# A change to a kernel

A Trainium2 kernel in raw Bass. Each change is traced through the code before it is run; then its result is given, and at the end why.

## The inputs

From the reference program:

~~~python
D_MODEL = 2048
BATCH = 1
SEQ = 512
DEPTH = 1
DEC_BATCH = 1
DEC_SEQ = 32
PAST_LEN = 512
CHUNK = 64
MIX_WIDTH = D_MODEL
A_DK = 64
A_DV = 2 * A_DK
A_HEADS = (MIX_WIDTH // 2) // A_DV
B_DH = 64
B_HEADS = (MIX_WIDTH // 2) // B_DH
B_KV_HEADS = B_HEADS // 4
B_GROUP = B_HEADS // B_KV_HEADS
WINDOW = 128
WINDOW_CHUNKS = WINDOW // CHUNK
D_FF = ((11 * D_MODEL // 4) + 127) // 128 * 128
CONV_W = 3
Q_BLOCK = 128
EPS = 1e-6
NEG = -1e30
A_QW = A_HEADS * 2 * A_DK
A_KW = A_HEADS * 2 * A_DK
A_VW = A_HEADS * A_DV
B_QW = B_HEADS * B_DH
B_KW = B_KV_HEADS * B_DH
B_VW = B_KV_HEADS * B_DH
IN_WIDTH = A_QW + A_KW + A_VW + B_QW + B_KW + B_VW
IN_SPLITS = [A_QW, A_QW + A_KW, A_QW + A_KW + A_VW, A_QW + A_KW + A_VW + B_QW,
             A_QW + A_KW + A_VW + B_QW + B_KW]
kernel_name = 'hybrid_diffattn_sinkswa_convffn_stream'
~~~

The reference program's inputs, by name, type and shape:

~~~text
x_prompt: float32 [1, 512, 2048]
x_sample: float32 [1, 32, 2048]
cache_a_k: float32 [1, 1, 512, 8, 128]
cache_a_v: float32 [1, 1, 512, 8, 128]
cache_b_k: float32 [1, 1, 128, 4, 64]
cache_b_v: float32 [1, 1, 128, 4, 64]
state_conv: float32 [1, 1, 2, 11264]
c_prompt: float32 [1, 2048]
c_sample: float32 [1, 2048]
w_mod: float32 [1, 2048, 12288]
b_mod: float32 [1, 12288]
g_attn: float32 [1, 2048]
w_in: float32 [1, 2048, 4608]
lambda_q1: float32 [1, 64]
lambda_k1: float32 [1, 64]
lambda_q2: float32 [1, 64]
lambda_k2: float32 [1, 64]
subln_g: float32 [1, 128]
sinks: float32 [1, 16]
w_out: float32 [1, 2048, 2048]
g_ffn: float32 [1, 2048]
w_up: float32 [1, 2048, 11264]
conv_w: float32 [1, 3, 11264]
conv_b: float32 [1, 11264]
w_down: float32 [1, 5632, 2048]
g_final: float32 [2048]
~~~

## The kernel

This version passes the check below. Parts that the changes do not touch are left out, as marked.

~~~python
from contextlib import ExitStack
import concourse.bass as bass
from concourse import mybir
F32 = mybir.dt.float32
F32R = mybir.dt.float32r
ALU = mybir.AluOpType
ACT = mybir.ActivationFunctionType
AX = mybir.AxisListType
P = 128
D = 2048
KT = D // P
TP, TS = 512, 32
T = TP + TS
QT = TP // P
H0 = T // 2
HALF = [(0, H0), (H0, T - H0)]
PIECES = [[(0, H0, 0)], [(H0, TP - H0, 0), (TP, TS, 1)]]
BLK = 8
CW = BLK * P
NR = 4
NW = 4
PAST = 512
CHUNK = 64
A_HEADS, A_DK, A_DV = 8, 64, 128
# ... lines 25 to 28 left out
FT = DFF // P
# ... lines 30 to 32 left out
LAMBDA_INIT = 0.2
NEG_LARGE = -2.0 ** 110
LOWEST = -3.0e38
# ... lines 36 to 45 stand in the diff
EK = CW // EG
EPG = KT // EK
EC = E_GROUPS * EPG
# ... lines 49 to 60 left out
TURNS = [(h, i) for h in range(A_HEADS) for i in range(6)]
# ... lines 62 to 78 left out
    for hf in range(ZH):
# ... lines 80 to 121 left out
for _k, (_hf, _p, _n, _t, _x) in enumerate(SLOTS):
    if _k and SLOTS[_k - 1][3] is not None and has_out(SLOTS[_k - 1][3]):
# ... lines 124 to 126 left out
USE6 = {x: n + 1 for n, x in enumerate(BANK6)}
OUTS = [t for t in range(len(TURNS)) if has_out(t)]
OUT_COUNT = {t: n + 1 for n, t in enumerate(OUTS)}
OUT_A = {t: n + 1 for n, t in enumerate([t for t in OUTS if is_a(t)])}
OUT_B = {t: n + 1 for n, t in enumerate([t for t in OUTS if not is_a(t)])}
def prev_out(k, back):
    t = SLOTS[k - back][3] if k >= back else None
    return t if t is not None and has_out(t) else None
# ... lines 135 to 149 stand in the diff
        x, qi = SLABS[c // 2]
        return 2 if x == "q" and qi >= A_HEADS else 1
    return 4 if c % 2 else 1
LOADED = {}
_count = [0] * NR
for _r, _x in enumerate(STREAM):
    _count[_r % NR] += 16 * (chunk_dmas(_x[1]) if _x[0] == "w" else 1)
    LOADED[_x] = _count[_r % NR]
FFN_RAW = list(_count)
FC0 = ZH + OH
SC0 = EC + FC0
assert len(STREAM) % NR == FC0 % NR == EC % NR == 0
# ... lines 162 to 165 left out
def build(nc, A, O):
    w_in, w_out, w_mod = A["w_in"][0], A["w_out"][0], A["w_mod"][0]
# ... lines 168 to 170 left out
    with ctx:
        def on(stack, name, shape, dt=F32):
            return stack.enter_context(nc.sbuf_tensor(name, shape, dt))
        def sem(name):
            return ctx.enter_context(nc.semaphore(name))
        w_raw = [on(ctx, f"w_raw{i}", [P, CW]) for i in range(NR)]
        w_hi = [on(ctx, f"w_hi{i}", [P, CW], F32R) for i in range(NW)]
        w_lo = [on(ctx, f"w_lo{i}", [P, CW], F32R) for i in range(NW)]
        cols = on(ctx, "cols", [P, 9, P])
        mod = on(ctx, "mod", [P, MOD_TILES, 2])
        cs = on(ctx, "cs", [P, KT, 2])
        ident = on(ctx, "ident", [P, P])
        ones = on(ctx, "ones", [P, P])
# ... lines 184 to 187 left out
        CT, BT, GT, CONV_W, CONV_B, STATE = 0, 1, 2, 3, 6, 7
# ... lines 189 to 196 left out
        xT = on(st0, "xT", [P, KT, T])
# ... lines 198 to 214 left out
        scores = [on(st1, f"scores{i}", [P, 1024]) for i in range(2)]
        probsT = on(st1, "probsT", [P, 512])
        o_raw = on(st1, "o_raw", [P, P])
# ... lines 218 to 223 stand in the diff
        gsub = on(st1, "gsub", [P, P])
        st1.close()
        st2 = ExitStack()
        x1 = on(st2, "x1", [P, KT, T])
        st3 = st2
        ext = [on(st3, f"ext{i}", [P, TP + 2 * (TS + 2)]) for i in range(2)]
        cv = [on(st3, f"cv{i}", [P, T + 2]) for i in range(2)]
        n2_st = ExitStack()
        n2 = [on(n2_st, f"n2_{x}", [P, T]) for x in ("sq", "acc", "rstd")]
# ... lines 233 to 242 left out
        G = [bank(0), bank(1)]
        S = [bank(2, 2), bank(4, 2)]
        B6, B7 = bank(6), bank(7)
        ld_x, ld_rows, ld_small, scratch_out = sem("ld_x"), sem("ld_rows"), sem("ld_small"), sem("scratch_out")
        ld_c, c_hi, c_lo = sem("ld_c"), sem("c_hi"), sem("c_lo")
        e_ev, e_t, e_tev = sem("e_ev"), sem("e_t"), sem("e_tev")
        sq_mul, sq_add = sem("sq_mul"), sem("sq_add")
        ld_raw = [sem(f"ld_raw{i}") for i in range(NR)]
        consts, rows_t, rows_ev, cs_ok = sem("consts"), sem("rows_t"), sem("rows_ev"), sem("cs_ok")
# ... lines 252 to 257 stand in the diff
        g_done, g_free = sem("g_done"), sem("g_free")
        lam_dot, lam_exp, small_ok = sem("lam_dot"), sem("lam_exp"), sem("small_ok")
        tab_ok = sem("tab_ok")
        t_score, t_ttr, t_exp, t_comb = sem("t_score"), sem("t_ttr"), sem("t_exp"), sem("t_comb")
        b6_done, b6_free = sem("b6_done"), sem("b6_free")
        t_pv, t_o, t_rstd, t_on_a, t_on_b = sem("t_pv"), sem("t_o"), sem("t_rstd"), sem("t_on_a"), sem("t_on_b")
        t_ot, t_otev = sem("t_ot"), sem("t_otev")
        st_k, st_v, ld_pk, ld_pv = sem("st_k"), sem("st_v"), sem("ld_pk"), sem("ld_pv")
        xr = [sem(f"xr{i}") for i in range(4)]
        u_done, u_ev, c_gate, c_val, c_silu, y_mul, y_hi_ok, y_ok = (
            sem(x) for x in ("u_done", "u_ev", "c_gate", "c_val", "c_silu", "y_mul", "y_hi_ok", "y_ok"))
        d_done, d_ev = sem("d_done"), sem("d_ev")
        f_mul, f_t, f_eva, f_evd, store = sem("f_mul"), sem("f_t"), sem("f_eva"), sem("f_evd"), sem("store")
        uc_t, uc_ev = sem("uc_t"), sem("uc_ev")
        ld_sub, st_win, st_conv = sem("ld_sub"), sem("st_win"), sem("st_conv")
        ext_ok, cv_ok = sem("ext_ok"), sem("cv_ok")
        block = ctx.enter_context(nc.Block())
        def w_in_cols(s):
# ... lines 276 to 279 left out
            if x == "q":
                head = 2 * B_GROUP * m + (i - A_HEADS) % 4
                return [(base + B_DH * head, B_DH), (base + B_DH * (head + B_GROUP), B_DH)]
            return [(base + B_HEADS * B_DH + (256 if x == "v" else 0) + P * m, P)]
        @block.sync
        def _(sp):
            for r, x in enumerate(STREAM):
                slot = r % NR
                if r == SUM_AT + 2:
                    sp.wait_ge(xt_ev, KT)
                    sp.dma_start(scratch.rearrange("k p t -> p k t"), xT[:, :, :]).then_inc(scratch_out, 16)
                if r >= NR:
                    old = STREAM[r - NR]
# ... lines 293 to 299 stand in the diff
                    sp.dma_start(w_raw[slot][:, :].rearrange("p (k n) -> p k n", n=EG),
# ... lines 301 to 309 stand in the diff
                    for c0, n in w_in_cols(s):
                        src = w_in[1024 * half:1024 * half + 1024, c0:c0 + n]
                        sp.dma_start(dst[:, :, at:at + n], src.rearrange("(k p) n -> p k n", p=P)
                                     ).then_inc(ld_raw[slot], 16)
                        at += n
                else:
                    n, half = (x[1] - ZH) // 2, x[1] % 2
                    if half == 0:
                        sp.dma_start(dst, w_out[0:1024, P * n:P * n + P].rearrange("(k p) n -> p k n", p=P)
                                     ).then_inc(ld_raw[slot], 16)
                    else:
                        for u in range(2):
                            for m in range(2):
                                r0 = 1024 + 512 * m + 256 * u
                                src = w_out[r0:r0 + 256, P * n:P * n + P]
                                sp.dma_start(dst[64 * u:64 * u + 64, 4 * m:4 * m + 4, :],
                                             src.rearrange("(i p) n -> p i n", p=64)
                                             ).then_inc(ld_raw[slot], 16)
            def up(c, nth, j, k, base):
                slot = c % NR
                sp.wait_ge(s_lo, nth - NR + 1)
                sp.dma_start(w_raw[slot][:, :].rearrange("p (k n) -> p k n", n=P),
                             w_up[1024 * k:1024 * k + 1024, bass.ds(base + P * j, P)]
                             .rearrange("(k p) n -> p k n", p=P)).then_inc(ld_raw[slot], 16)
            def down(c, nth, g, n0_):
                slot = c % NR
                sp.wait_ge(s_lo, nth - NR + 1)
                sp.dma_start(w_raw[slot][:, :].rearrange("p (k n) -> p k n", n=256),
                             w_down[bass.ds(g * (GRP * P), GRP * P), P * n0_:P * n0_ + 256]
                             .rearrange("(k p) n -> p k n", p=P)).then_inc(ld_raw[slot], 16)
            for j in range(GRP):
                for n in range(4):
                    up(4 * j + n, SC0 + 4 * j + n, j, n % 2, DFF * (n // 2))
            with sp.Fori(0, NG - 1) as i:
# ... lines 344 to 350 left out
            for q in range(4):
                sp.wait_ge(f_eva, 2 * (q + 1))
                sp.wait_ge(f_evd, 2 * (q + 1))
# ... lines 354 to 357 left out
            sp.wait_ge(store, 16 * 8)
        @block.gpsimd
        def _(pool):
            own = [0]
            def step(ins):
                own[0] += 1
                ins.then_inc(pool_own, 1)
                pool.wait_ge(pool_own, own[0])
            pool.memset(ones[:, :], 1.0).then_inc(consts, 1)
            step(pool.memset(ident[:, :], 0.0))
# ... lines 368 to 372 left out
            pool.tensor_tensor(pair[0:4, :], ident[0:4, 0:2], ident[0:4, 2:4], ALU.add).then_inc(consts, 1)
            for kt in range(KT):
                pool.wait_ge(xt_ev, kt + 1)
                if kt >= 2:
                    pool.wait_ge(sq_add, max(1, kt - 2))
# ... lines 378 to 385 stand in the diff
                if item == "p":
                    return
                if item == "s":
                    lo = 0 if ki < A_HEADS else P - TS
                    for x, b, sm in (("v", v_nat[ki % 2], st_v), ("k", k_nat, st_k)):
                        if ki < A_HEADS:
                            dst = O[f"a{x}_s"][0, 0, :, ki, :]
                        else:
                            m = ki - A_HEADS
                            dst = O[f"b{x}_s"][0, 0, lo:, 2 * m:2 * m + 2, :].rearrange("t h d -> t (h d)")
                        pool.dma_start(dst, b[0:TS, 4 * P:5 * P]).then_inc(sm, 16)
                elif ki < A_HEADS:
                    dst = O[f"a{item}_p"][0, 0, :, ki, :].rearrange("(t p) d -> p t d", p=P)
                    pool.dma_start(dst, buf[:, 0:512].rearrange("p (t d) -> p t d", d=P)).then_inc(sem_, 16)
                else:
                    m = ki - A_HEADS
                    dst = O[f"b{item}_p"][0, 0, :, 2 * m:2 * m + 2, :].rearrange("t h d -> t (h d)")
                    pool.dma_start(dst, buf[:, 384:512]).then_inc(sem_, 16)
            def load_past(which, ki):
                buf, sm = (past_k, ld_pk) if which == "k" else (past_v, ld_pv)
                if ki < A_HEADS:
                    src = A[f"cache_a_{which}"][0, 0, :, ki, :].rearrange("(t p) d -> p t d", p=P)
                    pool.dma_start(buf[:, :].rearrange("p (t d) -> p t d", d=P), src).then_inc(sm, 16)
                else:
                    m = ki - A_HEADS
                    src = A[f"cache_b_{which}"][0, 0, :, 2 * m:2 * m + 2, :].rearrange("t h d -> t (h d)")
                    pool.dma_start(buf[:, 0:P], src).then_inc(sm, 16)
# ... lines 413 to 428 left out
            def table(qi):
# ... lines 430 to 432 left out
                if qi < A_HEADS:
                    pool.tensor_scalar(tab[qi % 2][:, :], tab_a[:, :], slope_a(qi), None, ALU.mult
                                       ).then_inc(tab_ok, 1)
                else:
                    m, i = (qi - A_HEADS) // 4, (qi - A_HEADS) % 4
                    for e in range(2):
                        ins = pool.tensor_scalar(tab[qi % 2][:, 256 * e:256 * e + 256], tab_b[:, :],
                                                 slope_b(8 * m + 4 * e + i), None, ALU.mult)
                    ins.then_inc(tab_ok, 1)
            def rstd(t):
                pool.wait_ge(t_o, OUT_A[t])
                n = pv_blocks(t)[0][0]
# ... lines 445 to 454 stand in the diff
                    table(next_table)
                    next_table += 1
# ... lines 457 to 461 left out
                if pt is not None and TURNS[pt][1] == (5 if is_a(pt) else 3):
                    last_of_kv = pt + 1 == len(TURNS) or kv_of(TURNS[pt + 1][0]) != kv_of(TURNS[pt][0])
                    if last_of_kv and next_pv < 10:
# ... lines 465 to 476 stand in the diff
                pool.dma_start(dst, u_rows[0:2 * FT, r, :]).then_inc(st_conv, 16)
            pool.wait_ge(st_conv, 64)
            pool.wait_ge(st_win, 32)
        @block.scalar
        def _(act):
            own = [0]
            def step(ins):
                own[0] += 1
                ins.then_inc(act_own, 1)
                act.wait_ge(act_own, own[0])
# ... lines 487 to 489 left out
            act.dma_start(rows[0:MOD_TILES, BT, :], tiled(A["b_mod"][0])).then_inc(ld_rows, 16)
# ... lines 491 to 511 left out
            def root(n, dst):
                act.wait_ge(ss_ok, n + 1)
                act.activation(dst, bank(4 if n else 0, 2)[:, 0:T], ACT.Sqrt, bias=eps, scale=1.0 / D).then_inc(sd_ok, 1)
            def affine(n, kt, src, h, scale_row, shift_row):
                act.wait_ge(n_mul, KT * n + kt + 1)
                if kt >= 2:
                    act.wait_ge(x_ok, KT * 2 * n + kt - 1)
                for a, c, g in ((0, TP, 0), (TP, TS, 1)):
                    ins = act.activation(h[:, a:a + c], src[:, a:a + c], ACT.Identity,
                                         bias=mod[:, shift_row + kt, g:g + 1],
                                         scale=mod[:, scale_row + kt, g:g + 1])
                step(ins)
                act.activation(x_hi[:, kt, :], h[:, 0:T], ACT.Copy).then_inc(n_hi, 1)
            def hi(c, raw, count):
                act.wait_ge(ld_raw[raw], count)
                act.activation(w_hi[c % NW][:, :], w_raw[raw][:, :], ACT.Copy).then_inc(s_hi, 1)
            def hi_early(c):
                if c >= NW:
                    act.wait_ge(g_done, 2 * ((c - NW) // 2) + 2)
                else:
                    act.wait_ge(m_used, EC - NW + c + 1)
                hi(c, RAW_OF[("w", c)] % NR, LOADED[("w", c)])
            def group_out(g):
# ... lines 535 to 537 left out
                act.activation(mod_rows[g % 2][0:4, :], bank(7 - g % 2)[0:4, :], ACT.Copy).then_inc(e_ev, 1)
            def scale_shift(kt):
                act.wait_ge(n_mul, kt + 1)
                act.wait_ge(mod_ok, kt // EGT + 1)
# ... lines 542 to 550 stand in the diff
                    act.wait_ge(m_used, e - NW + 1)
                hi(e, e % NR, LOADED[("e", e)])
                if e % EPG == LAG - 1 and e >= EPG:
                    group_out(e // EPG - 1)
                kt = e - X_AT - LAG + 1
                if 0 <= kt < KT:
                    act.wait_ge(xt_t, kt + 1)
                    act.activation(xT[:, kt, :], bank(2 * (kt % 2), 2)[:, 0:T], ACT.Copy).then_inc(xt_ev, 1)
                if e == X_AT:
                    act.wait_ge(lam_dot, 2)
                    act.activation(tiny[:, 4:6], tiny[:, 6:8], ACT.Exp).then_inc(lam_exp, 1)
# ... lines 562 to 570 stand in the diff
            for kt in range(len(NORM_AT), KT):
                scale_shift(kt)
                if kt > len(NORM_AT):
                    h_hi(kt - 1)
            h_hi(KT - 1)
            for k, (hf, part, parts, t, item) in enumerate(SLOTS):
                pt, pp = prev_out(k, 1), prev_out(k, 2)
                if pt is not None and is_a(pt):
                    act.wait_ge(b6_done, USE6[("p", pt)])
                    if pv_blocks(pt)[0][0] == P:
                        n = P * len(pv_blocks(pt)[0][3])
                        act.activation(probsT[:, 0:n], B6[:, 0:n], ACT.Copy).then_inc(b6_free, 1)
                    else:
                        act.activation(probsT[:, 0:P], B6[:, 0:P], ACT.Copy)
# ... lines 585 to 590 stand in the diff
                    ins.then_inc(t_otev, 1)
                if t is not None:
                    act.wait_ge(t_ttr, t + 1)
                    st = stats[:, t % 4, :]
                    for np_, _pc, sc, n, _tc, _e, _q, _k, i in segments(t):
                        n += 0 if is_a(t) else 1
                        sb = scores[t % 2][0:np_, sc:sc + n]
                        ins = act.activation(sb, sb, ACT.Exp, bias=st[0:np_, 4 + i:5 + i],
                                             accum_out=st[0:np_, 8 + i:9 + i])
# ... lines 600 to 605 stand in the diff
                        act.wait_ge(t_otev, len(OUTS) if kt == KT - 1 else OUT_COUNT[4 * (kt - 8) + 51] if kt >= 8
                                    else OUT_COUNT[6 * kt + 5])
                        act.activation(x_hi[:, kt, :], oT[:, kt, :], ACT.Copy).then_inc(n_hi, 1)
                if pt is not None:
                    act.wait_ge(t_pv, OUT_COUNT[pt])
                    act.wait_ge(t_comb, OUT_COUNT[pt])
                    st = stats[:, pt % 4, :]
                    if is_a(pt):
                        n = pv_blocks(pt)[0][0]
                        inv = st[0:n, 12:13]
                        act.activation(o_raw[0:n, :], B7[0:n, 0:P], ACT.Copy, scale=inv)
                        act.activation(square[0:n, :], B7[0:n, 0:P], ACT.Square, scale=inv,
                                       accum_out=st[0:n, 17:18]).then_inc(t_o, 1)
                    else:
                        for o, (n, c, _tok, _b) in enumerate(pv_blocks(pt)):
                            for e in range(2):
                                a = c + 64 * e
                                ins = act.activation(o_norm[0:n, a:a + 64], B7[0:n, a:a + 64], ACT.Copy,
                                                     scale=st[0:n, 12 + 2 * o + e:13 + 2 * o + e])
                        ins.then_inc(t_on_b, 1)
                if item:
                    ki, x = item
                    act.wait_ge(b6_done, USE6[("x", ki, x)])
                    if x == "v":
                        if ki >= 2:
                            act.wait_ge(st_v, 32 * (ki - 1))
                        act.activation(v_nat[ki % 2][:, 0:512], B6[:, :], ACT.Copy).then_inc(b6_free, 1)
                    elif x == "s":
                        if ki:
                            act.wait_ge(st_k, 32 * ki)
                        act.activation(v_nat[ki % 2][0:TS, 4 * P:5 * P], B6[0:TS, 0:P], ACT.Copy)
                        act.activation(k_nat[0:TS, 4 * P:5 * P], B6[0:TS, P:2 * P], ACT.Copy).then_inc(b6_free, 1)
                    elif x == "p":
                        n = 4 * P if ki < A_HEADS else P
                        act.activation(past_kT[:, 0:n], B6[:, 0:n], ACT.Copy).then_inc(b6_free, 1)
# ... lines 641 to 648 stand in the diff
                hi(n, n % NR, count if i is None else i * (LOOP_CHUNKS // NR * 16) + count)
            act.wait_ge(g_done, ZH + OH)
            hi_ffn((0, None))
            hi_ffn((1, None))
            root(1, n2[2][:, :])
            for kt in range(KT):
                affine(1, kt, cv[kt % 2], ext[kt % 2], SC_F, SH_F)
            act.wait_ge(x_ok, 3 * KT)
# ... lines 657 to 711 left out
        def _(dve):
            own = [0]
            def step(ins):
                own[0] += 1
                ins.then_inc(dve_own, 1)
                dve.wait_ge(dve_own, own[0])
# ... lines 718 to 725 left out
            def add_square(kt, x, sq, acc):
# ... lines 727 to 730 left out
                ins = dve.tensor_tensor(acc, acc, sq, ALU.add)
# ... lines 732 to 735 left out
            def scales(row, g_row, count):
                for g in range(2):
                    ins = dve.scalar_tensor_tensor(out=mod[:, row:row + count, g], in0=mod[:, row:row + count, g],
                                                   scalar=1.0, in1=cols[:, GT, g_row:g_row + count],
                                                   op0=ALU.add, op1=ALU.mult)
                ins.then_inc(mod_ok, 1)
# ... lines 742 to 758 left out
            def group_mod(g):
                t0 = early_tile(g)
                dve.wait_ge(e_t, g + 1)
                for st in range(2):
                    ins = dve.tensor_tensor(mod[:, t0:t0 + EGT, st], bank(5)[:, 2 * t0 + st:2 * (t0 + EGT):2],
# ... lines 764 to 768 left out
            def h_lo(kt):
                dve.wait_ge(n_hi, kt + 1)
                dve.tensor_tensor(x_lo[:, kt, :], xT[:, kt, :], x_hi[:, kt, :].bitcast(F32), ALU.subtract
                                  ).then_inc(x_ok, 1)
            for e in range(EC):
# ... lines 774 to 784 left out
                if e == X_AT + 2:
                    dve.wait_ge(lam_exp, 1)
                    step(dve.tensor_tensor(tiny[:, 3:4], tiny[:, 5:6], tiny[:, 4:5], ALU.subtract))
                    step(dve.tensor_scalar(neg_lam, tiny[:, 3:4], -LAMBDA_INIT, None, ALU.add))
                kt = e - X_AT - LAG
                if 1 <= kt < KT:
# ... lines 791 to 793 left out
                    ins = dve.tensor_tensor(n0_acc[:, :], n0_sq[0][:, :] if kt == 1 else n0_acc[:, :],
                                            n0_sq[kt % 2][:, :], ALU.add)
                    ins.then_inc(sq_ok if kt == KT - 1 else sq_add, 1)
                if e == SUM_AT + LAG:
                    dve.wait_ge(sd_ok, 1)
# ... lines 799 to 806 stand in the diff
            dve.wait_ge(ld_sub, 16)
            dve.tensor_scalar(gsub[:, :], gsub[:, :], 1.0 - LAMBDA_INIT, None, ALU.mult).then_inc(small_ok, 1)
# ... lines 809 to 826 stand in the diff
                dve.wait_ge(tab_ok, qi + 1)
                st, sb, segs = stats[:, t % 4, :], scores[t % 2], segments(t)
                head = lambda e: 8 * ((qi - A_HEADS) // 4) + (qi - A_HEADS) % 4 + 4 * e
# ... lines 830 to 832 left out
                for np_, pc, sc, n, tc, e, _q, _k, c in segs:
                    first = LOWEST if is_a(t) else sinks[0:np_, head(e):head(e) + 1]
                    ins = dve.tensor_tensor_reduce(sb[0:np_, sc:sc + n], S[t % 2][0:np_, pc:pc + n],
                                                   tab[qi % 2][0:np_, tc:tc + n], 1.0, first, ALU.add, ALU.max,
                                                   st[0:np_, c:c + 1])
# ... lines 838 to 843 left out
            def combine(t):
                qi, i = TURNS[t]
                dve.wait_ge(t_exp, t + 1)
                st = stats[:, t % 4, :]
# ... lines 848 to 867 left out
            for k, (hf, part, parts, t, item) in enumerate(SLOTS):
# ... lines 869 to 873 left out
                if pt is not None and not is_a(pt):
                    dve.wait_ge(b6_done, USE6[("p", pt)])
                    if TURNS[pt][1] < 3:
                        dve.tensor_copy(probsT[:, :], B6[:, :]).then_inc(b6_free, 1)
                    else:
                        dve.tensor_copy(probsT[:, 0:2 * P], B6[:, 0:2 * P])
                        for e in range(2):
                            c = 256 + 64 * e
                            dve.tensor_copy(probsT[:, c:c + TS], B6[:, c:c + TS])
                            ins = dve.tensor_copy(probsT[0:TS, c + TS:c + 2 * TS], B6[0:TS, c + TS:c + 2 * TS])
# ... lines 884 to 889 stand in the diff
                        dve.tensor_tensor(x_lo[:, kt, :], oT[:, kt, :], x_hi[:, kt, :].bitcast(F32), ALU.subtract
                                          ).then_inc(x_ok, 1)
                if t is not None and has_out(t):
                    combine(t)
                if pt is not None and is_a(pt):
                    dve.wait_ge(t_rstd, OUT_A[pt])
# ... lines 896 to 902 stand in the diff
                                                   scalar=mod[:, gate + n, g:g + 1], in1=x1[:, n, a:a + m],
                                                   op0=ALU.mult, op1=ALU.add)
                return ins
            for hf in range(ZH, ZH + OH):
                if hf + 2 < FC0:
                    lo_early(hf + 2)
                n, h = (hf - ZH) // 2, hf % 2
# ... lines 910 to 919 stand in the diff
            lo_ffn((0, None))
            lo_ffn((1, None))
            inverse(1, n2[2][:, :])
            dve.wait_ge(mod_ok, KT // EGT + 1)
            normalise(1, x1, [cv[0][:, 0:T], cv[1][:, 0:T]], [ext[0][:, 0:T], ext[1][:, 0:T]], n2[2][:, :])
            dve.wait_ge(x_ok, 3 * KT)
# ... lines 926 to 928 left out
            def conv(x, J, done):
# ... lines 930 to 936 left out
                dve.tensor_scalar(cv[x][:, :], ext[x][:, 2:T + 4], w(2), cols[:, CONV_B, bass.ds(tile, 1)],
                                  ALU.mult, ALU.add).then_inc(cv_ok, 1)
                dve.wait_ge(cv_ok, J * 4 + (2 * x + 1))
                dve.scalar_tensor_tensor(out=cv[x][:, :], in0=ext[x][:, 1:T + 3], scalar=w(1), in1=cv[x][:, :],
                                         op0=ALU.mult, op1=ALU.add).then_inc(cv_ok, 1)
                dve.wait_ge(cv_ok, J * 4 + (2 * x + 2))
                dve.scalar_tensor_tensor(out=cv[x][:, :], in0=ext[x][:, 0:T + 2], scalar=w(0), in1=cv[x][:, :],
                                         op0=ALU.mult, op1=ALU.add).then_inc(done, 1)
# ... lines 945 to 947 left out
            def hidden(J, par, jj, f, has_down, last):
# ... lines 949 to 968 left out
                for a, n, g in ((0, TP, 0), (TP, TS, 1)):
                    ins = dve.tensor_tensor(y_lo[par][:, jj, a:a + n], cv[1][:, a + 2 * g:a + 2 * g + n],
# ... lines 971 to 1003 left out
        def _(pe):
# ... lines 1005 to 1015 left out
            def group_columns(g):
# ... lines 1017 to 1019 left out
                for t in range(EGT):
                    col = 2 * (early_tile(g) + t)
                    mm = pe.matmul(bank(5)[:, col:col + 2], mod_rows[g % 2][0:4, P * t:P * t + P], pair[0:4, :],
# ... lines 1023 to 1025 left out
            for e in range(EC):
# ... lines 1027 to 1032 left out
                for k in range(EK):
                    kt = EK * (e % EPG) + k
                    for part in (w_hi, w_lo):
                        mm = pe.matmul(bank(7 - g % 2)[0:4, :], c_parts[:, kt, :], part[e % NW][:, EG * k:EG * k + EG],
                                       start=(kt == 0 and part is w_hi), stop=(kt == KT - 1 and part is w_lo))
                mm.then_inc(m_used, 1)
# ... lines 1039 to 1043 left out
                if 0 <= kt < KT:
# ... lines 1045 to 1051 left out
                    pe.transpose(b[:, TP:T], x_nat[QT][0:TS, P * kt:P * kt + P], ident[0:TS, 0:TS]).then_inc(xt_t, 1)
# ... lines 1053 to 1056 left out
                    group_columns(g - 1)
            group_columns(E_GROUPS - 1)
            def products(out, n, hi_w, lo_w, hi_x, lo_x, first, last):
# ... lines 1060 to 1073 stand in the diff
                a, n = HALF[h]
                for kt in kts:
                    c = 2 * s + kt // BLK
# ... lines 1077 to 1084 stand in the diff
                        pe.wait_ge(x_ok, (KT if hf else 0) + kt + 1)
                    w = slice(P * (kt % BLK), P * (kt % BLK) + P)
                    mm = products(G[h], n, w_hi[c % NW][:, w], w_lo[c % NW][:, w], x_hi[:, kt, a:a + n],
                                  x_lo[:, kt, a:a + n], kt == 0, kt == KT - 1)
                    if kt == KT - 1:
                        mm.then_inc(g_done, 1)
            def z_ready(ki_or_qi, what):
                pe.wait_ge(g_free, 2 * SLAB_OF[(what, ki_or_qi)] + 2)
            def score(t):
                qi, i = TURNS[t]
# ... lines 1095 to 1099 left out
                for np_, pc, _sc, _n, _tc, e, q0, keys, _c in segments(t):
                    r = slice(64 * e, 64 * e + 64)
                    for src, k0, n in keys:
# ... lines 1103 to 1105 left out
                        mm = pe.matmul(S[t % 2][0:np_, pc:pc + n], zq[qi % 2][r, q0:q0 + np_], kk, start=True, stop=True)
                        pc += n
                mm.then_inc(t_score, 1)
# ... lines 1109 to 1111 left out
            def turn_probs(t):
# ... lines 1113 to 1117 left out
                for np_, _c, _tok, blocks in pv_blocks(t):
                    for sc, n, _src, _tile, _vc, _vn, _oc, tc in blocks:
                        mm = pe.transpose(B6[0:n, tc:tc + np_], scores[t % 2][0:np_, sc:sc + n], ident[0:np_, 0:np_])
                mm.then_inc(b6_done, 1)
            def values(t):
# ... lines 1123 to 1127 left out
                for np_, _c, tok, blocks in pv_blocks(t):
                    if tok == TP:
                        pe.wait_ge(ld_pv, 16 * (ki + 1))
                    for j, (_sc, n, src, tile, vc, vn, oc, tc) in enumerate(blocks):
# ... lines 1132 to 1134 left out
                        mm = pe.matmul(B7[0:np_, oc:oc + vn], probsT[0:n, tc:tc + np_], v, start=first, stop=last)
                mm.then_inc(t_pv, 1)
            def turn_output(t):
# ... lines 1138 to 1141 left out
                for np_, c, _tok, _b in pv_blocks(t):
                    mm = pe.transpose(B7[:, 256 + c:256 + c + np_], o_norm[0:np_, c:c + P], ident[0:np_, 0:np_])
                mm.then_inc(t_ot, 1)
            def kv_item(ki, x):
                z_ready(ki, "v" if x in "vs" else "k")
                bank6(USE6[("x", ki, x)])
                if x == "v":
                    for t in range(QT):
                        mm = pe.transpose(B6[:, P * t:P * t + P], zv[:, P * t:P * t + P], ident[:, :])
                elif x == "s":
                    pe.transpose(B6[0:TS, 0:P], zv[:, TP:T], ident[:, :])
                    mm = pe.transpose(B6[0:TS, P:2 * P], zk[ki % 2][:, TP:T], ident[:, :])
                elif x == "p":
                    pe.wait_ge(ld_pk, 16 * (ki + 1))
                    for t in range(4 if ki < A_HEADS else 1):
                        mm = pe.transpose(B6[:, P * t:P * t + P], past_k[:, P * t:P * t + P], ident[:, :])
                else:
                    for t in range(0 if ki < A_HEADS else 3, QT):
                        mm = pe.transpose(B6[:, P * t:P * t + P], zk[ki % 2][:, P * t:P * t + P], ident[:, :])
                mm.then_inc(b6_done, 1)
            for k, (hf, part, parts, t, item) in enumerate(SLOTS):
                pt, pp = prev_out(k, 1), prev_out(k, 2)
# ... lines 1164 to 1185 left out
            def up(J, f, x):
                for h, (a, n) in enumerate(HALF):
                    if not isinstance(J, int) or J:
                        pe.wait_ge(u_ev, J * 4 + (2 * x + h - 3))
                    for kt in range(KT):
# ... lines 1191 to 1196 left out
                        mm = products(bank(2 * x + h), n, w_hi[c % NW][:, w], w_lo[c % NW][:, w], x_hi[:, kt, a:a + n],
                                      x_lo[:, kt, a:a + n], kt == 0, kt == KT - 1)
                    mm.then_inc(u_done, 1)
            def down(Jd, f, par):
                for q in range(8):
# ... lines 1202 to 1206 left out
                    for kt in range(GRP):
                        w = slice(256 * kt + P * nn, 256 * kt + P * nn + P)
                        mm = products(bank(4 + q % 4), n, w_hi[c % NW][:, w], w_lo[c % NW][:, w], y_hi[par][:, kt, a:a + n],
# ... lines 1210 to 1229 left out
            for r in range(4):
                mm = pe.transpose(bank(3)[0:2 * FT, P * r:P * r + P], u_last[:, :, r], ident[:, :])
# ... lines 1232 to 1252 left out
def kernel(**inputs):
# ... lines 1254 to 1258 left out
    for name in _INS:
        a = np.ascontiguousarray(inputs[name])
        arrays[f"in_{name}"] = a
        A[name] = nc.dram_tensor(f"in_{name}", a.shape, mybir.dt.from_np(a.dtype), kind="ExternalInput").ap()
    for name, shape in _OUTS:
        O[name] = nc.dram_tensor(f"out_{name}", shape, F32, kind="ExternalOutput").ap()
# ... lines 1265 to 1267 left out
~~~

## The check

Each version is built for the chip and then run in the instruction-level simulator with its race detector on. The run must end, and the outputs must be finite and agree with the reference within bounds. A version can fail by a data race, a semaphore race, a deadlock, NaN or inf, wrong values, a read of memory that it has not written, or a refusal by the build. The simulator fills memory that was never written with NaN and refuses most reads of bytes that still belong to an earlier tile.

## Change 1, to the kernel above

~~~diff
--- before.py
+++ after.py
@@ -36,10 +36,13 @@
 ZSLABS = 36
 ZH = 2 * ZSLABS
 OH = 2 * KT
-MOD_FIRST = 4
 MOD_EARLY = 32
 MOD_TILES = 96
 SH_A, SC_A, GT_A, SH_F, SC_F, GT_F = range(0, MOD_TILES, KT)
+LG = 256
+LGT = LG // P
+LK = CW // LG
+LPG = KT // LK
 EG = 512
 EGT = EG // P
 E_GROUPS = MOD_EARLY // EGT
@@ -135,15 +138,28 @@
 X_AT = 8
 SUM_AT = X_AT + KT + 2
 LAG = NW
-NORM_AT = {32 + 2 * k if k < 4 else 40 + 2 * (k - 4) if k < 8 else 56 + 2 * (k - 8): k for k in range(12)}
+NORM_AT = {34 + 2 * k if k < 8 else 57 + 2 * (k - 8): k for k in range(12)}
+LATE1 = 21 * LPG
+LATE2 = (MOD_TILES - MOD_EARLY) // LGT * LPG - LATE1
+LATE_AT = [4 + n * 62 // LATE1 for n in range(LATE1)] + [ZH + 1 + n * 28 // LATE2 for n in range(LATE2)]
+SUM_OF = {LATE_AT[LPG * g + LPG - 1] + 1: g for g in range((LATE1 + LATE2) // LPG)}
+assert len(SUM_OF) == (LATE1 + LATE2) // LPG and max(SUM_OF) < ZH + OH
+def late_of(hf, part, parts):
+    if hf is None:
+        return [], []
+    c = [n for n, h in enumerate(LATE_AT) if h == hf]
+    if parts == 1:
+        return c[:1], c[1:]
+    return (c[:1] if part == 0 else c[1:] if part == 1 else []), []
 def early_tile(g):
     return (SC_A if g % 2 else SH_A) + EGT * (g // 2)
 STREAM = [("e", _e) for _e in range(EC)] + [("w", 0), ("w", 1)]
 for _hf in range(ZH + OH):
-    if MOD_FIRST <= _hf < MOD_FIRST + MOD_TILES - MOD_EARLY:
-        STREAM += [("mod", _hf - MOD_FIRST, 0), ("mod", _hf - MOD_FIRST, 1)]
+    _late = [("mod", _n) for _n, _h in enumerate(LATE_AT) if _h == _hf]
+    STREAM += _late[:1]
     if _hf + 2 < ZH + OH:
         STREAM.append(("w", _hf + 2))
+    STREAM += _late[1:]
 RAW_OF = {x: r for r, x in enumerate(STREAM)}
 def chunk_dmas(c):
     if c < ZH:
@@ -218,6 +234,9 @@
         o_norm = on(st1, "o_norm", [P, 2 * P])
         square = on(st1, "square", [P, P])
         oT = on(st1, "oT", [P, KT, T])
+        late = oT[:, KT - 4:KT, :].rearrange("p k n -> p (k n)")
+        acc_d, acc_p = ([late[:, LG * (2 * x + i):LG * (2 * x + i) + LG] for i in range(2)] for x in range(2))
+        late_prod = late[:, 4 * LG:4 * LG + CW]
         tab_a = on(st1, "tab_a", [P, TAB])
         tab_b = on(st1, "tab_b", [P, 256])
         tab = [on(st1, f"tab{i}", [P, TAB]) for i in range(2)]
@@ -252,6 +271,7 @@
         xt_t, xt_ev = sem("xt_t"), sem("xt_ev")
         sq_ok, ss_ok, sd_ok, rs_ok = sem("sq_ok"), sem("ss_ok"), sem("sd_ok"), sem("rs_ok")
         m_used, m_late, mod_ok = sem("m_used"), sem("m_late"), sem("mod_ok")
+        late_d, late_act, late_p, n_aff2 = sem("late_d"), sem("late_act"), sem("late_p"), sem("n_aff2")
         n_mul, n_aff, n_hi, x_ok = sem("n_mul"), sem("n_aff"), sem("n_hi"), sem("x_ok")
         act_own, dve_own, pool_own = sem("act_own"), sem("dve_own"), sem("pool_own")
         s_hi, s_lo = sem("s_hi"), sem("s_lo")
@@ -293,7 +313,8 @@
                     if old[0] != "mod":
                         sp.wait_ge(s_lo, old[1] + 1 + (EC if old[0] == "w" else 0))
                     else:
-                        sp.wait_ge(m_late, old[1] + 1)
+                        sp.wait_ge(late_d, LK * (old[1] + 1))
+                        sp.wait_ge(late_act, old[1] + 1)
                 dst = w_raw[slot][:, :].rearrange("p (k n) -> p k n", n=P)
                 if x[0] == "e":
                     c0, r0 = P * early_tile(x[1] // EPG), EK * P * (x[1] % EPG)
@@ -301,9 +322,10 @@
                                  w_mod[r0:r0 + EK * P, c0:c0 + EG].rearrange("(k p) n -> p k n", p=P)
                                  ).then_inc(ld_raw[slot], 16)
                 elif x[0] == "mod":
-                    c0 = P * (MOD_EARLY + x[1])
-                    src = w_mod[1024 * x[2]:1024 * x[2] + 1024, c0:c0 + P]
-                    sp.dma_start(dst, src.rearrange("(k p) n -> p k n", p=P)).then_inc(ld_raw[slot], 16)
+                    c0, r0 = P * MOD_EARLY + LG * (x[1] // LPG), LK * P * (x[1] % LPG)
+                    sp.dma_start(w_raw[slot][:, :].rearrange("p (k n) -> p k n", n=LG),
+                                 w_mod[r0:r0 + LK * P, c0:c0 + LG].rearrange("(k p) n -> p k n", p=P)
+                                 ).then_inc(ld_raw[slot], 16)
                 elif x[1] < ZH:
                     s, half = x[1] // 2, x[1] % 2
                     at = 0
@@ -378,8 +400,19 @@
                 pool.tensor_tensor(n0_sq[kt % 2][:, :], xT[:, kt, :], xT[:, kt, :], ALU.mult).then_inc(sq_mul, 1)
             pool.wait_ge(scratch_out, 16)
             pool.wait_ge(rs_ok, 1)
+            def scale_shift(kt):
+                pool.wait_ge(mod_ok, kt // EGT + 1)
+                pool.wait_ge(n_mul, kt + 1)
+                for a, c, g in ((0, TP, 0), (TP, TS, 1)):
+                    ins = pool.tensor_scalar(xT[:, kt, a:a + c], xT[:, kt, a:a + c], mod[:, SC_A + kt, g:g + 1],
+                                             mod[:, SH_A + kt, g:g + 1], ALU.mult, ALU.add)
+                ins.then_inc(n_aff, 1)
             for kt in range(KT):
                 pool.tensor_tensor(xT[:, kt, :], xT[:, kt, :], n0_rstd[:, :], ALU.mult).then_inc(n_mul, 1)
+                if kt < 2 * EGT:
+                    scale_shift(kt)
+            for kt in range(2 * EGT, 3 * EGT):
+                scale_shift(kt)
             def natural(ki, item):
                 sem_, buf = (st_v, v_nat[ki % 2]) if item == "v" else (st_k, k_nat)
                 pool.wait_ge(b6_free, USE6[("x", ki, item)])
@@ -445,10 +478,28 @@
                 s = stats[0:n, t % 4, :]
                 step(pool.tensor_scalar(s[:, 18:19], s[:, 17:18], 1.0 / A_DV, EPS, ALU.mult, ALU.add))
                 pool.tensor_tensor(s[:, 19:20], s[:, 18:19], minus_half[0:n, :], ALU.pow).then_inc(t_rstd, 1)
+            def late_add(n):
+                g, p = n // LPG, n % LPG
+                if p == 0 and g >= 2:
+                    pool.wait_ge(m_late, g - 1)
+                if n == LATE1:
+                    pool.wait_ge(x_ok, 2 * KT)
+                pool.wait_ge(late_act, n + 1)
+                acc, prod = acc_p[g % 2], lambda k: late_prod[:, LG * k:LG * k + LG]
+                if n:
+                    pool.wait_ge(late_p, n)
+                for k in range(1 if p == 0 else 0, LK):
+                    ins = pool.tensor_tensor(acc, prod(0) if p == 0 and k == 1 else acc, prod(k), ALU.add)
+                    if k < LK - 1:
+                        step(ins)
+                ins.then_inc(late_p, 1)
             table(0)
             next_table, next_pk, next_pv = 1, 1, 1
             for k, (hf, part, parts, t, item) in enumerate(SLOTS):
                 pt = prev_out(k, 1)
+                begin, end = late_of(hf, part, parts)
+                for n in begin:
+                    late_add(n)
                 if pt is not None and is_a(pt):
                     rstd(pt)
                 if t is not None and TURNS[t][1] == 0 and next_table < 16:
@@ -465,12 +516,16 @@
                         pool.wait_ge(t_pv, OUT_COUNT[pt])
                         load_past("v", next_pv)
                         next_pv += 1
+                for n in end:
+                    late_add(n)
             pool.wait_ge(t_otev, len(OUTS))
             pool.wait_ge(st_k, 16 * 20)
             pool.wait_ge(st_v, 16 * 20)
             for q in range(4):
                 pool.dma_start(x1[:, 4 * q:4 * q + 4, :], scratch[4 * q:4 * q + 4].rearrange("k p t -> p k t")
                                ).then_inc(xr[q], 16)
+            for n in range(LATE1, LATE1 + LATE2):
+                late_add(n)
             pool.wait_ge(uc_ev, 1)
             for r in range(4):
                 dst = O["conv_p" if r < 2 else "conv_s"][0, 0, r % 2, :].rearrange("(j p) -> j p", p=P)
@@ -542,9 +597,12 @@
                 for a, c, g in ((0, TP, 0), (TP, TS, 1)):
                     ins = act.activation(xT[:, kt, a:a + c], xT[:, kt, a:a + c], ACT.Identity,
                                          bias=mod[:, SH_A + kt, g:g + 1], scale=mod[:, SC_A + kt, g:g + 1])
-                ins.then_inc(n_aff, 1)
+                ins.then_inc(n_aff2, 1)
             def h_hi(kt):
-                act.wait_ge(n_aff, kt + 1)
+                if kt < len(NORM_AT):
+                    act.wait_ge(n_aff, kt + 1)
+                else:
+                    act.wait_ge(n_aff2, kt - len(NORM_AT) + 1)
                 act.activation(x_hi[:, kt, :], xT[:, kt, :], ACT.Copy).then_inc(n_hi, 1)
             for e in range(EC):
                 if e >= NW:
@@ -562,9 +620,19 @@
                 if e == SUM_AT + LAG:
                     root(0, n0_rstd[:, :])
                 if e in NORM_AT:
-                    scale_shift(NORM_AT[e])
-                if e - 1 in NORM_AT:
-                    h_hi(NORM_AT[e - 1])
+                    h_hi(NORM_AT[e])
+            def late_mul(n):
+                x = ("mod", n)
+                act.wait_ge(ld_raw[RAW_OF[x] % NR], LOADED[x])
+                if n:
+                    act.wait_ge(late_p, n)
+                if n == LATE1:
+                    act.wait_ge(x_ok, 2 * KT)
+                for k in range(LK):
+                    kt = LK * (n % LPG) + k
+                    ins = act.activation(late_prod[:, LG * k:LG * k + LG], w_raw[RAW_OF[x] % NR][:, LG * k:LG * k + LG],
+                                         ACT.Copy, scale=cs[:, kt, 1:2])
+                ins.then_inc(late_act, 1)
             hi_early(0)
             hi_early(1)
             group_out(E_GROUPS - 1)
@@ -585,6 +653,8 @@
                         act.activation(probsT[0:TS, P:P + TS], B6[0:TS, P:P + TS], ACT.Copy).then_inc(b6_free, 1)
                 if pp is not None:
                     act.wait_ge(t_ot, OUT_COUNT[pp])
+                    if TURNS[pp][0] >= KT - 4:
+                        act.wait_ge(m_late, LATE1 // LPG)
                     for n, c, tok, _b in pv_blocks(pp):
                         ins = act.activation(oT[:, TURNS[pp][0], tok:tok + n],
                                              B7[:, 256 + c:256 + c + n], ACT.Copy)
@@ -600,6 +670,9 @@
                     ins.then_inc(t_exp, 1)
                 if hf is not None and part == 0 and hf + 2 < FC0:
                     hi_early(hf + 2)
+                begin, end = late_of(hf, part, parts)
+                for n in begin:
+                    late_mul(n)
                 if hf is None:
                     for kt in TAIL_SPLITS[k - TAIL]:
                         act.wait_ge(g_done, ZH)
@@ -641,8 +714,14 @@
                     else:
                         c0 = 0 if ki < A_HEADS else 3 * P
                         act.activation(k_nat[:, c0:512], B6[:, c0:512], ACT.Copy).then_inc(b6_free, 1)
-            for hf in range(ZH, ZH + OH - 2):
-                hi_early(hf + 2)
+                for n in end:
+                    late_mul(n)
+            for hf in range(ZH, ZH + OH):
+                if hf + 2 < FC0:
+                    hi_early(hf + 2)
+                for x in late_of(hf, 0, 1):
+                    for n in x:
+                        late_mul(n)
             def hi_ffn(f):
                 n, i = f
                 count = FFN_RAW[n % NR] + 16 * (n // NR + 1)
@@ -799,8 +878,8 @@
                     dve.reciprocal(n0_rstd[:, :], n0_rstd[:, :]).then_inc(rs_ok, 1)
                 if e % EPG == LAG + 2 and e >= EPG:
                     group_mod(e // EPG - 1)
-                if e - 1 in NORM_AT:
-                    h_lo(NORM_AT[e - 1])
+                if e in NORM_AT:
+                    h_lo(NORM_AT[e])
             group_mod(E_GROUPS - 1)
             for kt in range(len(NORM_AT), KT):
                 h_lo(kt)
@@ -809,18 +888,39 @@
             dve.wait_ge(small_ok, 1)
             def lo_early(c):
                 lo(c, RAW_OF[("w", c)] % NR, EC + c)
+            def late_out(hf):
+                if hf not in SUM_OF:
+                    return None
+                tile = MOD_EARLY + LGT * SUM_OF[hf]
+                for st in range(2):
+                    ins = dve.tensor_tensor(mod[:, tile:tile + LGT, st], G[hf % 2][:, H0 + st:H0 + 2 * LGT:2],
+                                            cols[:, BT, tile:tile + LGT], ALU.add)
+                return ins
+            def late_sum(n):
+                x = ("mod", n)
+                g = n // LPG
+                dve.wait_ge(ld_raw[RAW_OF[x] % NR], LOADED[x])
+                if n % LPG == 0 and g >= 2:
+                    dve.wait_ge(m_late, g - 1)
+                if n == LATE1:
+                    dve.wait_ge(x_ok, 2 * KT)
+                for k in range(LK):
+                    kt = LK * (n % LPG) + k
+                    w, c = w_raw[RAW_OF[x] % NR][:, LG * k:LG * k + LG], cs[:, kt, 0:1]
+                    if kt == 0:
+                        ins = dve.tensor_scalar(acc_d[g % 2], w, c, None, ALU.mult)
+                    else:
+                        dve.wait_ge(late_d, KT * g + kt)
+                        ins = dve.scalar_tensor_tensor(out=acc_d[g % 2], in0=w, scalar=c, in1=acc_d[g % 2],
+                                                       op0=ALU.mult, op1=ALU.add)
+                    ins.then_inc(late_d, 1)
             def z_out(hf):
                 dve.wait_ge(g_done, hf + 1)
                 x, i = SLABS[hf // 2]
                 buf = zq[i % 2] if x == "q" else zk[i % 2] if x == "k" else zv
                 a, n = HALF[hf % 2]
                 ins = dve.tensor_scalar(buf[:, a:a + n], G[hf % 2][:, 0:n], SCALE if x == "q" else 1.0, None, ALU.mult)
-                j = hf - MOD_FIRST
-                if 0 <= j < MOD_TILES - MOD_EARLY:
-                    tile = MOD_EARLY + j
-                    ins = dve.tensor_scalar(mod[:, tile, :], G[hf % 2][:, H0:H0 + 2], cols[:, BT, tile:tile + 1], None,
-                                            ALU.add)
-                ins.then_inc(g_free, 1)
+                (late_out(hf) or ins).then_inc(g_free, 1)
             def softmax_max(t):
                 qi, i = TURNS[t]
                 dve.wait_ge(t_score, t + 1)
@@ -884,6 +984,9 @@
                         ins.then_inc(b6_free, 1)
                 if hf is not None and part == 0 and hf + 2 < FC0:
                     lo_early(hf + 2)
+                begin, end = late_of(hf, part, parts)
+                for n in begin:
+                    late_sum(n)
                 if hf is None:
                     for kt in TAIL_SPLITS[k - TAIL]:
                         dve.wait_ge(n_hi, KT + kt + 1)
@@ -896,7 +999,8 @@
                     n = pv_blocks(pt)[0][0]
                     dve.scalar_tensor_tensor(out=o_norm[0:n, 0:P], in0=o_raw[0:n, :], scalar=stats[0:n, pt % 4, 19:20],
                                              in1=gsub[0:n, :], op0=ALU.mult, op1=ALU.mult).then_inc(t_on_a, 1)
-            scales(SC_F, KT, KT)
+                for n in end:
+                    late_sum(n)
             def gated(n, h, b, gate):
                 for a, m, g in PIECES[h]:
                     ins = dve.scalar_tensor_tensor(out=x1[:, n, a:a + m], in0=b[:, a - HALF[h][0]:a - HALF[h][0] + m],
@@ -910,10 +1014,16 @@
                 if h == 0 and n % 4 == 0:
                     dve.wait_ge(xr[n // 4], 16)
                 dve.wait_ge(g_done, hf + 1)
-                gated(n, h, G[h], GT_A).then_inc(g_free, 1)
+                ins = gated(n, h, G[h], GT_A)
+                (late_out(hf) or ins).then_inc(g_free, 1)
+                for x in late_of(hf, 0, 1):
+                    for c in x:
+                        late_sum(c)
                 if h:
                     dve.wait_ge(g_free, hf + 1)
                     add_square(n, x1, n2[0][:, :], n2[1][:, :])
+            dve.wait_ge(g_free, ZH + OH)
+            scales(SC_F, KT, KT)
             def lo_ffn(f):
                 n, i = f
                 lo(n, n % NR, SC0 + n if i is None else i * LOOP_CHUNKS + (SC0 + n))
@@ -1060,14 +1170,14 @@
                 pe.matmul(out[:, 0:n], hi_w, hi_x, start=first, stop=False)
                 pe.matmul(out[:, 0:n], hi_w, lo_x, start=False, stop=False)
                 return pe.matmul(out[:, 0:n], lo_w, hi_x, start=False, stop=last)
-            def late_mod(j, hf):
-                for part in range(2):
-                    x = ("mod", j, part)
-                    raw = RAW_OF[x] % NR
-                    pe.wait_ge(ld_raw[raw], LOADED[x])
-                    for k in range(BLK):
-                        mm = pe.matmul(G[hf % 2][:, H0:H0 + 2], w_raw[raw][:, P * k:P * k + P], cs[:, BLK * part + k, :],
-                                       start=(part == 0 and k == 0), stop=(part == 1 and k == BLK - 1))
+            def late_group(g, hf):
+                pe.wait_ge(late_d, KT * (g + 1))
+                pe.wait_ge(late_p, LPG * (g + 1))
+                for t in range(LGT):
+                    for st, acc in enumerate((acc_d, acc_p)):
+                        c = H0 + 2 * t + st
+                        mm = pe.matmul(G[hf % 2][:, c:c + 1], acc[g % 2][:, P * t:P * t + P], ones[:, 0:1],
+                                       start=True, stop=True)
                 mm.then_inc(m_late, 1)
             def tiles(hf, kts):
                 s, h = hf // 2, hf % 2
@@ -1077,8 +1187,8 @@
                     if kt == 0:
                         if hf >= 2:
                             pe.wait_ge(g_free, hf - 1)
-                        if MOD_FIRST <= hf < MOD_FIRST + MOD_TILES - MOD_EARLY:
-                            late_mod(hf - MOD_FIRST, hf)
+                        if hf in SUM_OF:
+                            late_group(SUM_OF[hf], hf)
                     if kt % BLK == 0 and h == 0:
                         pe.wait_ge(s_lo, EC + c + 1)
                     if hf in (0, ZH):
~~~

### Trace

1. The diff, hunk by hunk.
   - Constants: `MOD_FIRST` goes. LG=256, LGT=2, LK=4, LPG=4.
   - Schedule: `LATE1`, `LATE2`, `LATE_AT`, `SUM_OF`, a new `NORM_AT`, and STREAM built from one-piece `("mod", n)` chunks.
   - Storage: `acc_d`, `acc_p` and `late_prod` are views of the last four heads of `oT`.
   - Semaphores: `late_d`, `late_act`, `late_p`, `n_aff2`.
   - sync: a new wait for a slot that held a mod chunk, and a new load shape.
   - gpsimd: `scale_shift` for kt 0..11, and `late_add`.
   - scalar: `late_mul`, `h_hi` on two semaphores, a `m_late` wait before oT heads 12..15.
   - vector: `late_sum`, `late_out`, and `scales(SC_F)` moved behind the output projection.
   - tensor: `late_group` replaces `late_mod` in G[hf%2], columns 272..275.

2. Sizes. EK=2, EPG=8, EGT=4 and E_GROUPS=8, so EC=64. ZH=72, OH=32, FC0=104, SC0=168. LATE1=84 and LATE2=32*4-84=44. The first part of `LATE_AT` runs from 4 to 4+83*62//84=65, the second from 73 to 73+43*28//44=100. `SUM_OF` has group 0 at hf 7, group 20 at 66, group 21 at 75 and group 31 at 101, below 104. STREAM has 64+2+128+102=296 entries, divisible by 4, so the assertion holds.

3. Views. The tail of oT is 4*544=2176 floats. `acc_d` takes 0..511, `acc_p` 512..1023, `late_prod` 1024..2047. They fit and are disjoint.

4. Arithmetic. For condition 0, DVE multiplies by `cs[:, kt, 0:1]` and accumulates. For condition 1, Act scales and Pool adds. For p==0, Pool starts with prod(0)+prod(1), then adds 2 and 3; otherwise it adds 0..3. `late_group` contracts partitions with `ones[:, 0:1]` into column H0+2t+st, and `late_out` reads `H0 + st:H0 + 2 * LGT:2`, so the columns match. Each small matmul is a whole group with start=True and the z matmuls start later in the same bank. By the Trainium skill's PSUM page a start clears bits and not data, so columns 272..275 survive. All operands of Pool are SBUF.

5. Can the double buffers be overwritten early? Group g reuses slot g%2 only after `m_late >= g-1`, which means group g-2 was contracted. `late_prod` is rewritten only after `late_p >= n`. The chain of `late_d` is KT*g+kt, equal to the increments so far. PE waits KT*(g+1) and LPG*(g+1). These close.

6. Can oT's real use collide? `oT` heads 12 and above are written after `m_late >= 21`, and chunk 84 on waits `x_ok >= 2*KT` on all three writers. Head 12's query slab should come around hf 64..65, so group 20 at hf 66 should not wait on that Act write; the slot table is left out, so this is only likely. Placement of `x1` and `n2` over oT also depends on omitted allocations.

7. Pool against Act within a slot: Pool's begin `late_add` waits for Act's begin `late_mul`, which follows Act's waits on `t_ttr` and `t_ot`. Tables are built one head ahead and `rstd` for pp happened a slot earlier, so the printed lines show no cycle.

8. The norm hunk: Pool raises `n_aff` 12 times for kt 0..11, in order, and Act's `n_aff2` counts kt 12..15; `h_hi` waits kt+1 or kt-11. `scale_shift` on Pool waits `n_mul` kt+1 after its own multiply. Consistent.

9. Ring of raw slots in STREAM: entry r waits for STREAM[r-4]. For a mod entry that is `late_d >= LK * (old[1] + 1)` and `late_act >= old[1] + 1`, exactly the two readers of chunk n. For "w" it is s_lo. Inside STREAM the reuse is sound.

10. What of reuse after STREAM ends? The FFN loads follow at once on the same queue, and the diff leaves them alone:
   `def up(c, nth, j, k, base):` ... `sp.wait_ge(s_lo, nth - NR + 1)`.
   The first call is c=0, nth=168, so it waits s_lo >= 165. A "w" chunk is done at `old[1] + 1 + EC`, so 165 names w100. This wait assumes that the last four entries of STREAM are w100..w103. Before the change mod chunks ended at hf 67, so they were.

11. The last entries now. The late offset n gives 73+n*28//44: n=40 → 98; n=41 → 99 (1148//44=26); n=42 → 99 (1176//44=26); n=43 → 100 (1204//44=27). Chunks are 84+n. Hence:
   - hf 98: mod124 (r=288), w100 (289).
   - hf 99: mod125 (290), w101 (291), mod126 (292).
   - hf 100: mod127 (293), w102 (294).
   - hf 101: w103 (295).
   Slots r%4: mod126 sits in w_raw[0], mod127 in w_raw[1], w102 in w_raw[2], w103 in w_raw[3].

12. Does anything else on SP order `up(0)` behind mod126's readers? Entry 294 waits for mod125 (late_d >= 504, late_act >= 126). Entry 295 waits for w101 (s_lo >= 166). Nothing waits late_d >= 508 or late_act >= 127. `up(0)` needs s_lo >= 165, already true, and issues its DMA into w_raw[0]. `up(1)` needs 166, also true, and writes w_raw[1].

13. Where are the readers then? DVE at hf 99 runs `lo_early(101)`, gated, `late_sum(125)`, `late_sum(126)`. SP is released by the end of chunk 125, just when DVE begins on w_raw[0] for 126. Act's `late_mul(126)` must first wait `late_p >= 126`, so Pool has to finish its adds for 125. mod127 is read only at hf 100, after `lo_early(102)` and g_done 101, while `up(1)` is already free to write w_raw[1]. So DMA writes and DVE/Act reads of those two slots have no order between them. Nothing on SP waits for mod126's load either; the DMA page says two DMAs are ordered only through a completion semaphore.

14. Side effects: `up(0)` also raises ld_raw[0], on which the readers of mod126 wait, so the count could be met by a foreign increment. By time, mod126 is likely loaded well before, since it was issued after mod124 was consumed; the plain overlap on the bytes is the stronger fault. If undetected, the gate and shift columns of the last group would be wrong.

15. Weighing: arithmetic, double buffers and the ring inside STREAM close. The uncovered access is the first FFN loads `up(0)` and `up(1)` over w_raw[0] and w_raw[1], still holding mod126 and mod127. The missing order exists on every schedule. The forecast is a data race on w_raw, with a semaphore race on ld_raw as the lesser possibility.

Verdict before the run: it fails with a data race (chance of passing: 5 in 100).

### Result

The version failed with a data race.

~~~text
RaceCondition: Single-core race (core 0)
WRITE(w_raw0) without proper synchronization with prior op READ(w_raw0) which is Activation instruction #1259, but this WRITE is only synchronized with Activation instructions through #1258. The current op is SDMA packets on HWDGE queue of SP (qSPDynamicHW) engines 0,1,2,3,4,5,6,7,8,9,10,11,12,13,14,15 (#361 on engine 0).
Prior Instruction I-5034 : ACT Activation wait:S[late_p]>=126 out=[dt.float32@oT_set+7552:[[8704, 128], [1, 256]]] in=[dt.float32@w_raw0_set:[[1024, 128], [1, 256]], 0, dt.float32@cs_set+17:[[32, 128], [1, 1]], 0] func=ActivationFunctionType.Copy 
Current Instruction I-833 :  SP DMACopy wait:S[s_lo]>=165 out=[dt.float32@w_raw0_set:[[1024, 128], [128, 8], [1, 128]]] in=[dt.float32@in_w_up_set:[[11264, 128], [1441792, 8], [1, 128]]] queue=qSPDynamicHW mode=Copy oob_is_err=True cce_op=AluOpType.bypass single_packet=False ant_dge_precooked=True  update:S[ld_raw0]+=16
~~~

## Trying a fix

Steps 11 to 13 found this: Activation #1259, waiting `late_p` >= 126, reads mod126 in `w_raw0`, while I-833 is `up(0)`, held only by `s_lo` >= 165. SP needs both readers' final counts before the first FFN load, which covers mod127 in `w_raw1` too.

~~~diff
--- before.py
+++ after.py
@@ -360,4 +360,6 @@
                              w_down[bass.ds(g * (GRP * P), GRP * P), P * n0_:P * n0_ + 256]
                              .rearrange("(k p) n -> p k n", p=P)).then_inc(ld_raw[slot], 16)
+            sp.wait_ge(late_d, LK * (LATE1 + LATE2))
+            sp.wait_ge(late_act, LATE1 + LATE2)
             for j in range(GRP):
                 for n in range(4):
~~~

The waits become `late_d` >= 512 and `late_act` >= 128, so DVE and Act have finished mod126 and mod127 before `up(0)`. That also orders the increments of `ld_raw` behind the readers' waits. All STREAM loads are already issued, and no late reader needs an FFN load, so no cycle appears. `up(2)` and `up(3)` keep correct `s_lo` counts. The remaining risk is a hidden fault in left-out placement or the slot table. Chance of passing: 85 in 100.

The patched version passed the check.

The run confirms that the race on `w_raw0` is gone and that the added waits bring no deadlock; the patched version was not run on a chip. The patch cures the fault but orders more than needed. `up(0)` needs only `late_d` >= 508 and `late_act` >= 127, not "both readers' final counts", so it gives up overlap with mod127's readers. Separate waits before `up(0)` and `up(1)` would keep it. The `w_raw1` pair was not tested alone.

## Why change 1 failed

The rule comes from the code and the message: a slot may be reloaded only after its last readers have signalled. Before the change, STREAM ended in four "w" chunks, so the `s_lo` count in `up` named the right readers. A chip could be harmed too (not run): the Trainium skill's overview says engines synchronize only through semaphores and calls unsynced access to the same memory a real hazard.

The trace in hindsight. Steps 10 to 13 decided it.

Step 13 has one false sentence: mod127 "is read only at hf 100, after `lo_early(102)` and g_done 101". That holds for DVE. Act's `late_mul(127)` follows `hi_early(102)`, which waits `g_done` 2*((102-4)//2)+2=100, and then `late_p >= 127`.

Step 14 also ends on a false sentence, "the gate and shift columns of the last group would be wrong". Group 31 covers tiles 32+2*31=94 and 95, and both lie in `GT_F` (80 to 95), so only gate columns are at stake.

The result confirms the Act pair on `w_raw0`. The DVE read and the `w_raw[1]` pair are likely and not named. Step 14's lesser possibility on `ld_raw[0]` is gone in the patched version, since SP waits `late_d >= 512` and `late_act >= 128` before `up(0)`, and those counts come after the readers' own waits on that semaphore.

Step 6 rested on left-out lines and a guess at the slot table; the passing run supports it.

To carry over. When a change alters which chunks end a ring-buffered stream, recompute the last NR entries and check that the first reloads after the stream are ordered after every reader of those chunks, by a wait on the readers' own semaphores or on a signal that comes after their reads.
